# A change to a kernel

A Trainium2 kernel in Tile. Each change is traced through the code before it is run; then its result is given, and at the end why.

## The inputs

From the reference program:

~~~python
D_MODEL = 1024
BATCH = 1
SEQ = 512
DEPTH = 1
GRID_W = 64
CTX_LEN = 256
EPS = 1e-6
N_MOD = 6
SSD_EXPAND = 2
D_SSD = SSD_EXPAND * D_MODEL
SSD_HEADDIM = 64
SSD_HEADS = D_SSD // SSD_HEADDIM
SSD_GROUPS = 4
SSD_HPG = SSD_HEADS // SSD_GROUPS
SSD_STATE = 128
SSD_CONV = 3
SSD_CHUNK = 128
D_BC = SSD_GROUPS * SSD_STATE
D_XBC = D_SSD + 2 * D_BC
DT_MIN = 1e-3
DT_MAX = 1e-1
ATT_HEADS = 16
ATT_KV_HEADS = 4
ATT_GROUP = ATT_HEADS // ATT_KV_HEADS
ATT_HEADDIM = 64
WINDOW = 128
ATT_BLOCK = 128
D_Q = ATT_HEADS * ATT_HEADDIM
D_KV = ATT_KV_HEADS * ATT_HEADDIM
ROPE_BASE = 10000.0
D_FF = 2816
FFN_CONV = 3
N_BRANCH = 2
Z0 = 0
XBC0 = Z0 + D_SSD
DT0 = XBC0 + D_XBC
Q0 = DT0 + 2 * SSD_HEADS
K0 = Q0 + D_Q
V0 = K0 + D_KV
G0 = V0 + D_KV
D_IN = G0 + N_BRANCH * D_MODEL
kernel_name = 'hybrid_ssd_swa_convffn_dit_block'
_drawn_inputs = setup_inputs
def setup_inputs(seed: int = 0) -> dict:
    key = jax.random.key(seed)
    ks = jax.random.split(key, 24)
    f32 = jnp.float32
    def nrm(k, shape, scale):
        return jax.random.normal(k, shape, f32) * scale
    dt0 = jnp.exp(jax.random.uniform(ks[10], (DEPTH, 2, SSD_HEADS), f32,
                                     math.log(DT_MIN), math.log(DT_MAX)))
    return {
        'x': nrm(ks[0], (BATCH, SEQ, D_MODEL), 1.0),
        'c': nrm(ks[1], (BATCH, D_MODEL), 1.0),
        'ctx': nrm(ks[2], (BATCH, CTX_LEN, D_MODEL), 1.0),
        'c_ctx': nrm(ks[3], (D_MODEL,), 1.0),
        'w_mod': nrm(ks[4], (DEPTH, D_MODEL, N_MOD * D_MODEL), 0.5 * D_MODEL ** -0.5),
        'b_mod': nrm(ks[5], (DEPTH, N_MOD * D_MODEL), 0.01),
        'norm1_g': 1.0 + nrm(ks[6], (DEPTH, D_MODEL), 0.05),
        'norm2_g': 1.0 + nrm(ks[7], (DEPTH, D_MODEL), 0.05),
        'w_in': nrm(ks[8], (DEPTH, D_MODEL, D_IN), D_MODEL ** -0.5),
        'ssd_conv_w': nrm(ks[9], (DEPTH, SSD_CONV, D_XBC), SSD_CONV ** -0.5),
        'ssd_conv_b': nrm(ks[11], (DEPTH, D_XBC), 0.01),
        'ssd_dt_bias': dt0 + jnp.log(-jnp.expm1(-dt0)),
        'ssd_a_log': jnp.log(jax.random.uniform(ks[12], (DEPTH, 2, SSD_HEADS), f32, 1.0, 16.0)),
        'ssd_d': 1.0 + nrm(ks[13], (DEPTH, SSD_HEADS), 0.1),
        'ssd_norm_g': 1.0 + nrm(ks[14], (DEPTH, D_SSD), 0.05),
        'w_o_ssd': nrm(ks[15], (DEPTH, D_SSD, D_MODEL), D_SSD ** -0.5),
        'w_o_att': nrm(ks[16], (DEPTH, D_Q, D_MODEL), D_Q ** -0.5),
        'att_sink': nrm(ks[17], (DEPTH, ATT_HEADS), 0.5),
        'w_out': nrm(ks[18], (DEPTH, D_MODEL, D_MODEL), D_MODEL ** -0.5),
        'w_up': nrm(ks[19], (DEPTH, D_MODEL, 2 * D_FF), D_MODEL ** -0.5),
        'ffn_conv_w': nrm(ks[20], (DEPTH, FFN_CONV, 2 * D_FF), FFN_CONV ** -0.5),
        'ffn_conv_b': nrm(ks[21], (DEPTH, 2 * D_FF), 0.01),
        'w_down': nrm(ks[22], (DEPTH, D_FF, D_MODEL), D_FF ** -0.5),
        'final_g': 1.0 + nrm(ks[23], (D_MODEL,), 0.05),
    }
def setup_inputs(seed=0):
    import zlib
    import numpy as np
    out = dict(_drawn_inputs(seed))
    spreads = {}
    factors = {'ctx': 3.87,
     'b_mod': 5.243,
     'norm1_g': 4.355,
     'norm2_g': 3.575,
     'ssd_conv_b': 23.441,
     'ssd_d': 55.552,
     'ssd_norm_g': 6.632,
     'att_sink': 8.0,
     'ffn_conv_b': 8.0}
    for name, (base, spread) in spreads.items():
        noise = np.random.default_rng([zlib.crc32(name.encode()), seed]).standard_normal(out[name].shape)
        drawn = base * np.exp(spread * noise) if base else spread * noise
        out[name] = __import__('jax').numpy.asarray(drawn.astype(out[name].dtype))
    for name, factor in factors.items():
        out[name] = (out[name] * factor).astype(out[name].dtype)
    return out
~~~

## The kernel

This version passes the check below. Parts that the changes do not touch are left out, as marked.

~~~python
from contextlib import ExitStack
import numpy as np
import concourse.bass as bass
import concourse.tile as tile
from concourse import bacc, bass_utils, mybir
from concourse._compat import with_exitstack
F32 = mybir.dt.float32
F32R = mybir.dt.float32r
U8 = mybir.dt.uint8
AF = mybir.ActivationFunctionType
ALU = mybir.AluOpType
AX = mybir.AxisListType
PSUM = bass.MemoryType.PSUM
DRAM = bass.MemoryType.DRAM
P = 128
D = 1024
L = 512
LC = 256
KT = D // P
EPS = 1e-6
NFF = 22
# ... lines 22 to 25 left out
V_FG = 64
# ... lines 27 to 32 left out
def raw(ap):
    return ap.bitcast(F32)
@with_exitstack
def tile_hybrid_layer(
    ctx: ExitStack,
    tc: tile.TileContext,
    xT: bass.AP,
    ctxT: bass.AP,
    cc: bass.AP,
    vecs: bass.AP,
    dta: bass.AP,
    bc: bass.AP,
    wm1: bass.AP,
    wm2: bass.AP,
    w0: bass.AP,
    wk: bass.AP,
    wv: bass.AP,
    wq: bass.AP,
    wx: bass.AP,
    wz: bass.AP,
    wg: bass.AP,
    woa: bass.AP,
    wos: bass.AP,
    wout: bass.AP,
    wup: bass.AP,
    wdn: bass.AP,
    ident_d: bass.AP,
    cos_d: bass.AP,
# ... lines 61 to 66 stand in the diff
    nc = tc.nc
    V, S, G, T = nc.vector, nc.scalar, nc.gpsimd, nc.tensor
    cpool = ctx.enter_context(tc.tile_pool(name="cpool", bufs=1))
    wpool = ctx.enter_context(tc.tile_pool(name="wpool", bufs=2))
    hpool = ctx.enter_context(tc.tile_pool(name="hpool", bufs=1))
    tpool = ctx.enter_context(tc.tile_pool(name="tpool", bufs=2))
    dpool = ctx.enter_context(tc.tile_pool(name="dpool", bufs=1, space=DRAM))
    banks_ = {}
    def psum_pools(**sizes):
        if banks_:
            banks_["s"].close()
# ... lines 78 to 87 stand in the diff
        if dbg is not None and name in dbg:
            nc.sync.dma_start(dbg[name], ap)
    def accb():
        return bank("acc")
    def misb():
        return bank("mis")
    TMP = {"ta": 3, "tb": 2, "tc": 2, "te": 2, "tm": 1}
    def tmp(tag):
        return tpool.tile([P, 512], F32, tag=tag, name=tag, bufs=TMP[tag])
    src = {}
    for i, n in enumerate((3, 3, 2)):
        src["v", i] = wv[i, :, : n * 320], n * 320
    for i in range(2):
        src["k", i] = wk[i], 1024
    for i in range(8):
        src["q", i] = wq[i], 1024
        src["oa", i] = woa[i], 1024
# ... lines 105 to 112 stand in the diff
        src["z", i] = wz[i], 1024
        src["g", i] = wg[i], 1024
    for i in range(24):
# ... lines 116 to 121 stand in the diff
        nc.sync.dma_start(r[:, :n], a)
        return r, n
    def split(r, n, hi, lo):
        S.copy(hi[:, :n], r[:, :n])
        V.tensor_tensor(lo[:, :n], r[:, :n], raw(hi[:, :n]), ALU.subtract)
    ELSEWHERE = {}
    def load(key):
        r, n = load_raw(key)
        if key[0] == "m":
            return r
        if key in ELSEWHERE:
            hi, lo = ELSEWHERE[key]()
            split(r, n, hi, lo)
            return hi, lo
        hi = wpool.tile([P, 1024], F32R, tag="whi", name="whi", bufs=2)
        lo = wpool.tile([P, 1024], F32R, tag="wlo", name="wlo", bufs=2)
        split(r, n, hi, lo)
        return hi, lo
    def run(prog, early=None):
        seq = [k for keys, _ in prog for k in keys]
        have, nload, nuse = {}, 0, 0
        for keys, fn in prog:
# ... lines 144 to 155 left out
    def gemm(targets, w, nk=KT, m=P, k0=0, first=True, last=True, ks=None):
        hi, lo = w
        for k in range(nk) if ks is None else ks:
            wh, wl = hi[:, k * m : (k + 1) * m], lo[:, k * m : (k + 1) * m]
            a, b = first and k == 0, last and k == nk - 1
            for ps, xh, xl in targets:
                T.matmul(ps, wh, xh[:, k0 + k, :], start=a, stop=False)
                T.matmul(ps, wh, xl[:, k0 + k, :], start=False, stop=False)
            for ps, xh, xl in targets:
                T.matmul(ps, wl, xh[:, k0 + k, :], start=False, stop=b)
            if BETWEEN and k % 3 == 1:
                BETWEEN.pop(0)()
    ident = cpool.tile([P, P], F32, name="ident")
    vec = cpool.tile([P, NV], F32, name="vec")
    ccs = cpool.tile([P, KT, 2], F32, name="ccs")
    bcs = cpool.tile([P, 48], F32, name="bcs")
    nsink = cpool.tile([P, 16], F32, name="nsink")
    dtv = cpool.tile([P, 2], F32, name="dtv")
    sel = cpool.tile([P, P], U8, name="sel")
    ones = cpool.tile([P, P], F32, name="ones")
    rmsc = cpool.tile([P, 2], F32, name="rmsc")
    phalf = cpool.tile([P, 4], F32, name="phalf")
    csil = cpool.tile([P, KT, 2], F32, name="csil")
    half = cpool.tile([P, NV - V_CW], F32, name="half")
    a1 = cpool.tile([P, KT, 2], F32, name="a1")
    s1 = cpool.tile([P, KT, 2], F32, name="s1")
    bp1 = cpool.tile([P, KT], F32, name="bp1")
    mod2 = cpool.tile([P, 32], F32, name="mod2")
    ta_d = dpool.tile([8, P, L], F32, name="ta_d")
    ts_d = dpool.tile([8, P, L], F32, name="ts_d")
    zs_d = dpool.tile([16, P, L], F32, name="zs_d")
    ao_d = dpool.tile([8, P, L], F32, name="ao_d")
    yz_d = dpool.tile([16, P, L], F32, name="yz_d")
# ... lines 189 to 194 stand in the diff
        return half[:, base - V_CW + i : base - V_CW + i + 1]
    def rms_sums(ps, part, nblk, c, first, last, late=False):
        for i in range(nblk):
            m = T.matmul(
                ps[:, i : i + 1], part[:, i * P : (i + 1) * P], rmsc[:, c : c + 1],
                start=first and i == 0, stop=last, skip_group_check=True,
            )
            if i == 0 and late:
                tc.keep_in_program_order(m)
    def rms_root(ps, nblk, eps):
        rs = cpool.tile([P, 4], F32, tag="rs", name="rs", bufs=2)
        ms = cpool.tile([P, 4], F32, tag="ms", name="ms", bufs=2)
        V.tensor_scalar_add(ms[:, :nblk], ps[:, :nblk], eps)
        G.tensor_tensor(rs[:, :nblk], ms[:, :nblk], phalf[:, :nblk], ALU.pow)
        return rs
    def rms_spread(rs, nblk, late=False, new=None):
        pb = (new or misb)()
        for i in range(nblk):
            m = T.transpose(pb[:, i * P : (i + 1) * P], rs[:, i : i + 1].to_broadcast([P, P]), ident)
            if i == 0 and late:
                tc.keep_in_program_order(m)
        return pb
# ... lines 217 to 219 left out
        ps = (new or misb)()
# ... lines 221 to 224 left out
        return rms_spread(rms_sums_of(parts, nblk, c, eps, new), nblk, new=new)
# ... lines 226 to 229 left out
    hlh = hpool.tile([P, KT, L], F32R, tag="hlh", name="hlh")
    hll = hpool.tile([P, KT, L], F32R, tag="hll", name="hll")
# ... lines 232 to 242 left out
    first = {}
    gates = []
    with tc.tile_pool(name="spool", bufs=1) as sp:
# ... lines 246 to 257 left out
            r = sp.tile([P, 640], F32, tag="w0", name="w0", bufs=4)
# ... lines 259 to 279 left out
        S.activation(csil, ccs, AF.Tanh, scale=0.5)
# ... lines 281 to 307 left out
        def split_w(j):
            hi = sp.tile([P, 640], F32R, tag="w0h", name="w0h", bufs=2)
            lo = sp.tile([P, 640], F32R, tag="w0l", name="w0l", bufs=2)
            split(w0_raw[j], 640, hi, lo)
            return hi, lo
        def squares(x_, q, n, ks):
            for k in ks:
                sq = tmp(("ta", "tb")[k % 2])[:, :n] if k else q
# ... lines 316 to 324 left out
        def scaled(j):
# ... lines 326 to 332 left out
        def products(j, w, h, gs=range(NG)):
            st, en = j == 0, j in (NU - 1, KT - 1)
            for a, b in ((0, 0), (0, 1), (1, 0)):
                for i in gs:
                    T.matmul(
                        pg[i], w[a][:, i * P : (i + 1) * P], h[b], start=st and a + b == 0, stop=en and a == 1,
                        skip_group_check=True,
# ... lines 340 to 357 left out
        def spread(x, n):
            r[x] = in_sbuf(rms_spread(r[x], n, new=accb), n, "r_" + x)
# ... lines 360 to 383 left out
        rows = {}
# ... lines 385 to 428 left out
    def z_step(i):
        def fn(w):
            ps = accb()
            gemm([LAT(ps)], w)
            t = tmp("tb")
            S.activation(t, ps, AF.Tanh, scale=0.5)
            o = tmp("te")
            V.scalar_tensor_tensor(o, t, 1.0, ps, ALU.add, ALU.mult)
            nc.sync.dma_start(zs_d[i], o)
        return [("z", i)], fn
    def g_step(i):
        def fn(w):
            ps = accb()
            gemm([LAT(ps)], w)
            t = tmp("tb")
            S.activation(t, ps, AF.Tanh, scale=0.5)
            nc.sync.dma_start((ts_d if i < 8 else ta_d)[i % 8], t)
        return [("g", i)], fn
    macc = {}
    def m_step(i):
        cg, kk = i // 4, i % 4
        def fn(r):
            if kk == 0:
                macc[0] = tmp("tm")
            acc = macc[0]
            for u in range(2):
                k = 2 * kk + u
                sc = csil[:, k, 0:1]
                if k == 0:
# ... lines 458 to 464 stand in the diff
                z = slice(4 * cg, 4 * cg + 4)
                V.tensor_reduce(mod2[:, z], ps.rearrange("p (c q) -> p c q", c=4), axis=AX.X, op=ALU.add)
                V.tensor_tensor(mod2[:, z], mod2[:, z], vec[:, V_BMOD + 16 + 4 * cg : V_BMOD + 20 + 4 * cg], ALU.add)
        return [("m", i)], fn
    a2pool = ExitStack()
    a2p = a2pool.enter_context(tc.tile_pool(name="a2pool", bufs=1, reuse_waits="tile"))
    att_pool = ExitStack()
    attp = att_pool.enter_context(tc.tile_pool(name="attpool", bufs=1, side="right", reuse_waits="tile"))
    att = attp.tile([P, 8, L], F32, name="att")
# ... lines 474 to 478 left out
    def rope_swap(ps, sw, i, scale):
        d, s = ((0, 32), (32, 0), (64, 96), (96, 64))[i]
        S.activation(sw[d : d + 32, :], ps[s : s + 32, :], AF.Copy, scale=scale)
    def rope_cos(ps, scale):
        r = tmp("tb")
        V.scalar_tensor_tensor(r, ps, scale, cosb, ALU.mult, ALU.mult)
# ... lines 485 to 505 left out
    def k_step(t):
        def fn(w):
            pl, pc = accb(), accb()
            gemm([LAT(pl)], w)
            gemm([CTX(pc)], w)
            r, rc = rope(pl, -0.125), tmp("tc")
            S.activation(rc[:, :LC], pc[:, :LC], AF.Copy, scale=-0.125)
            for x, z in ((r, KL), (rc, KC)):
                k_high(x, t, z)
                k_low(x, t, z)
            k_double(t)
        return [("k", t)], fn
    Q, F = {}, {}
# ... lines 519 to 522 left out
    def q_low(r, t):
        q = Q[2 * t], Q[2 * t + 1]
        lo = tmp("tc").bitcast(F32R)
# ... lines 526 to 549 left out
    def q_step(t):
        def fn(w):
            ps = accb()
            gemm([LAT(ps)], w)
            q_split(ps, t)
# ... lines 555 to 558 left out
    psum_pools(acc=(2, 1), score=(1, 2), pt=(3, 1), po=(1, 1))
# ... lines 560 to 566 left out
    NEXT = {"PE": 0.0, "ACT": 0.095, "DVE": 0.083}
    def plan():
        todo = {e: sorted((a for a in ATOMS.values() if a["engine"] == e), key=lambda a: a["rank"]) for e in NEXT}
        left = {e: sum(not a["late"] for a in q) for e, q in todo.items()}
        free, last, order = {"PE": 0.0, "ACT": 1.9, "DVE": 1.0}, dict.fromkeys(NEXT, (0.0, True)), []
# ... lines 572 to 618 left out
    def block_atoms(n, turned):
        j, b = divmod(n, 4)
        k0, k1 = max(b - 1, 0) * P, min(b + 2, 4) * P
# ... lines 622 to 730 left out
    def product_atoms(g, key, accs):
        kind, t = key
# ... lines 733 to 752 left out
        def rope_part(f):
            scale = -0.125 if kind == "k" else 1.0
# ... lines 755 to 784 left out
        last, late = "G%s.7" % G_, g >= OLD
# ... lines 786 to 839 left out
    def tables():
        d, prev = {}, []
        def op(name, engine, cost, fn, needs=None, rank=2e7):
            atom("D" + name, engine, cost, ["D" + n for n in (prev[-1:] if needs is None else needs)], rank, fn, late=True)
            prev.append(name)
        def rows(a, x):
            return 64 * a + 32 * x, 64 * a + 32 * x + 32
        def begin():
# ... lines 848 to 851 left out
            d["tb"] = cpool.tile([P, 256], F32, name="tb")
# ... lines 853 to 929 left out
    def table_turns(d, turned):
# ... lines 931 to 936 left out
        def put(n, o):
# ... lines 938 to 941 left out
            for i, z in enumerate(o()):
                S.copy(z, ps[:, : z.shape[1], i, :] if n == "dt" else ps[:, : z.shape[1], :, i, :])
# ... lines 944 to 946 left out
        ):
            g = len(turned)
            turned.append("D" + n)
            atom("TD" + n, "PE", 0.33, ["D" + x, "l" + turned[g - 3]], -1.0, lambda n=n, m=m: turn(n, m), load=0.055, late=True)
            atom("lD" + n, "ACT", 0.6, ["TD" + n], -1.0, lambda n=n, o=o: put(n, o), late=True)
    def split_atoms():
        def put(k, x):
            if x[k] is None:
                x[k] = attp.tile([P, L], F32R, tag="q", name="q", bufs=7)
            if x is atth:
                S.copy(x[k], att[:, k, :])
            else:
                V.tensor_tensor(x[k], att[:, k, :], raw(atth[k]), ALU.subtract)
        for k in range(8):
            r = 16e3 + k if k > 5 else 12100 + 400 * k
            done = ["f%d" % (4 * (k // 2) + b) for b in range(4)]
            old = ["S%d.3" % (7, 7, 7, 11, 11, 11, 15, 15)[k]]
# ... lines 964 to 969 stand in the diff
    OLD = len(BESIDE)
    BESIDE += [("oa", i) for i in range(2, 6)] + [("z", 14)] + [("oa", i) for i in range(6, 8)]
    RAW = []
    fill = [z_step(i) for i in range(16)] + [g_step(i) for i in range(NG, 16)]
    n2, n3 = 15, 26
    turned, accs = turn_atoms(), []
    for n in range(16):
        block_atoms(n, turned)
    split_atoms()
    for g, key in enumerate(BESIDE):
        product_atoms(g, key, accs)
# ... lines 981 to 986 stand in the diff
            if not a["late"]:
                a["emit"]()
        a2pool.close()
        apool.close()
        tabp = bpool.enter_context(tc.tile_pool(name="tabp", bufs=1, reuse_waits="tile"))
        TX, TU = (tabp.tile([P, 4, 2, 32], F32, name=n) for n in ("TX", "TU"))
        TD = tabp.tile([P, 6, 2, 32], F32, name="TD")
        TT = tabp.tile([P, 4, 32], F32, name="TT")
        eT = tabp.tile([P, 64, 4], F32, name="eT")
        ep = epool.enter_context(tc.tile_pool(name="epool", bufs=1, reuse_waits="tile"))
# ... lines 997 to 999 left out
    psum_pools(mis=(5, 1), acc=(3, 1))
    epool.close()
    att_pool.close()
    bp = bpool.enter_context(tc.tile_pool(name="bpool", bufs=1, reuse_waits="tile"))
    def conv_half(ps, n, base_w, base_b, i, stride, o):
        S.activation(o[:, :n], ps[:, :n], AF.Identity, scale=hcol(base_w, stride + i), bias=hcol(base_b, i))
        V.scalar_tensor_tensor(o[:, 1:n], ps[:, 0 : n - 1], hcol(base_w, i), o[:, 1:n], ALU.mult, ALU.add)
        V.scalar_tensor_tensor(o[:, 0 : n - 1], ps[:, 1:n], hcol(base_w, 2 * stride + i), o[:, 0 : n - 1], ALU.mult, ALU.add)
    def conv_silu(ps, n, i, o):
        a = tmp("ta")
# ... lines 1010 to 1028 left out
    def proj_steps(g):
# ... lines 1030 to 1051 left out
        def x_fn(ct, w):
# ... lines 1053 to 1057 left out
            for pp, n, dst in ((pl, L, d["xs"]), (pc, LC, d["xsc"])):
                xl = tmp("tc")
# ... lines 1060 to 1074 left out
    def square(late=True):
# ... lines 1076 to 1079 left out
        else:
            tag = "th" if late or len(F["ssq"]) % 4 == 0 else "E"
            sq = bp.tile([P, 512], F32, tag=tag, name="sq", bufs=3 if tag == "E" else 1)
# ... lines 1083 to 1087 left out
    def ssd_steps(g):
# ... lines 1089 to 1105 left out
        def states():
# ... lines 1107 to 1119 left out
            def first():
# ... lines 1121 to 1134 left out
        def chunk_in(c):
# ... lines 1136 to 1146 left out
            tok = slice(c * P, (c + 1) * P)
            T.matmul(cb[:, :P], d["BT"][:, tok], d["CT"][:, tok], start=True, stop=True)
            cbd = bp.tile([P, 1], F32, tag="cbd", name="cbd", bufs=2)
            junk = bp.tile([P, P], F32, tag="junk", name="junk", bufs=1)
# ... lines 1151 to 1156 left out
            for q in range(2):
                E = bp.tile([P, 4, P], F32, tag="E", name="E", bufs=3)
# ... lines 1159 to 1170 left out
        def chunk_out(c):
            xs, y, coef = d["xs"], d["y"], d["coef"]
            tok = slice(c * P, (c + 1) * P)
# ... lines 1174 to 1235 left out
    cp = c1pool.enter_context(tc.tile_pool(name="c1pool", bufs=1, reuse_waits="tile"))
    ldt = [cp.tile([P, L], F32, name="ld%d" % i) for i in range(3)]
    yh, yl = [None] * 4, [None] * 4
# ... lines 1239 to 1242 left out
            t = tmp("ta") if k < 3 else ldt[k % 3] if k % 6 < 3 else cp.tile([P, L], F32, tag="ld", name="ld", bufs=3)
# ... lines 1244 to 1247 left out
    mh = hpool.tile([P, 8, L], F32R, tag="hlh", name="mh")
    ml = hpool.tile([P, 8, L], F32R, tag="hll", name="ml")
# ... lines 1250 to 1258 left out
        V.scalar_tensor_tensor(ts, ts, 1.0, F["rs"], ALU.add, ALU.mult)
# ... lines 1260 to 1270 left out
    def os_first(x):
        def fn(*w):
            if x == 0:
                F["os"] = accb(), accb()
            else:
                rows = [merge_rows(o) for o in range(2)]
            first = [(0, o, range(4)) for o in range(2)] if x else [(0, i % 2, (i // 2,)) for i in range(8)]
            with tc.manual_schedule(engines={mybir.EngineType.PE}):
                for u, o, ks in first + [(1, o, range(4, 8)) for o in range(2)]:
                    u += 2 * x
                    gemm([(F["os"][o], yh[u], yl[u])], w[o], k0=-4 * (u % 2), first=u == 0, last=u == 3, ks=ks)
                    if u == 2 and o:
                        F["rs"] = in_sbuf(rms_spread(F["rm"], 4), 4, "r_s")
            if x == 0:
                F["rm"] = rms_sums_of([ssq], 4, 1, 4.0 * EPS, late=True)
            else:
                for o, r in enumerate(rows):
                    merge(F["os"][o], *r, o)
        return [("os", x), ("os", 2 + x)], fn
    def os_step(o):
        def fn(w0, w1):
            ts, ta, ao = merge_rows(o)
            gates(ts, ta, ao)
            ps = accb()
            for u in range(4):
                gemm([(ps, yh[u], yl[u])], (w0, w1)[u // 2], k0=-4 * (u % 2), first=u == 0, last=u == 3, ks=range(4 * (u % 2), 4 * (u % 2) + 4))
            merge(ps, ts, ta, ao, o)
        return [("os", 2 * o), ("os", 2 * o + 1)], fn
    x1 = [hpool.tile([P, 4, L], F32, tag=t, name="x1") for t in ("hch", "hcl")]
    q2 = hpool.tile([P, L], F32, name="q2")
# ... lines 1301 to 1304 left out
    HL = L // 2
    HALF = [slice(0, HL), slice(HL, L)]
    def add_square(q, x, o):
        if o == 0:
            S.activation(q, x, AF.Square)
        else:
            sq = tmp("tc")
            S.activation(sq, x, AF.Square)
            V.tensor_tensor(q, q, sq, ALU.add)
    def half_gemm(ps, xh, xl, z, w, m, k0, nk, after={}):
        wh, wl = w
        for k in range(m):
            n, c = k0 + k, slice(k * P, (k + 1) * P)
            h, l = xh[:, n, z], xl[:, n, z]
            T.matmul(ps[:, :HL], wh[:, c], h, start=n == 0, stop=False)
            T.matmul(ps[:, :HL], wh[:, c], l, start=False, stop=False)
            T.matmul(ps[:, :HL], wl[:, c], h, start=False, stop=n == nk - 1)
            if n in after:
                after[n]()
    def half_sums(pf, q, u):
        rms_sums(pf[:, 2 * u : 2 * u + 2], q[:, HALF[u]], 2, 0, u == 0, False)
    def half_squares(parts):
        r = []
        for n, x in enumerate(parts):
            r.append(tmp("te" if n > 1 else "tc")[:, :HL])
            S.activation(r[-1], x, AF.Square)
        return r
    def half_root(pf, sqs, u):
        for n, sq in enumerate(sqs):
            rms_sums(pf[:, 2 * u : 2 * u + 2], sq, 2, 0, False, n == len(sqs) - 1)
        return rms_root(pf[:, 2 * u : 2 * u + 2], 2, EPS)
    def piece_in(tag):
        def fn():
            t = cp.tile([P, 2, 1024], F32R, tag=tag, name="wlast")
            return t[:, 0, :], t[:, 1, :]
# ... lines 1340 to 1342 left out
    def out_step(o):
        def fn(w):
            xt = tmp("te")
            nc.sync.dma_start(xt, xT[o // 2, :, (o % 2) * L : (o % 2 + 1) * L])
            ps = accb()
            gemm([(ps, mh, ml)], w)
            if o == 0:
                V.tensor_scalar_mul(g1h, mod2[:, 0:8], 0.5)
            xo = x1[o // 4][:, o % 4, :]
            V.scalar_tensor_tensor(xo, ps, g1h[:, o : o + 1], xt, ALU.mult, ALU.add)
            add_square(q2, xo, o)
        return [("out", o)], fn
    def out_last(*w):
# ... lines 1356 to 1358 left out
        pf = F["pf"] = misb()
        F["r2"] = []
        def root():
            F["rs2"] = half_root(pf, F["sq2"], 0)
        def spread():
            F["r2"].append(rms_spread(F["rs2"], 2))
        with tc.manual_schedule(engines={mybir.EngineType.PE}):
            for u, z in enumerate(HALF):
                for i in range(3):
                    after = {}
                    if u == 1:
                        after = {0: {5: root}, 1: {4: spread}}.get(i, {})
                    if i == 2:
                        after[2] = lambda u=u: half_sums(pf, q2, u)
                    ps = accb()
                    half_gemm(ps, mh, ml, z, w[i], 8, 0, 8, after)
                    x = x1[1][:, 1 + i, z]
                    V.scalar_tensor_tensor(x, ps[:, :HL], g1h[:, 5 + i : 6 + i], xt[i][:, z], ALU.mult, ALU.add)
                F["sq2"] = half_squares([x1[1][:, 1 + i, z] for i in range(3)])
    h2h, h2l = mh, ml
    def norm2_k(k, u):
        a, s, z = a2[:, k : k + 1], mod2[:, 8 + k : 9 + k], HALF[u]
        xr = tmp("tb")[:, :HL]
        V.scalar_tensor_tensor(xr, x1[k // 4][:, k % 4, z], a, F["r2"][u][:, :HL], ALU.mult, ALU.mult)
        S.activation(h2h[:, k, z], xr, AF.Identity, bias=s)
        if k % 2:
            t = tmp("ta")[:, :HL]
            S.activation(t, xr, AF.Identity, bias=s)
# ... lines 1387 to 1397 stand in the diff
        th = tmp("tb")
# ... lines 1399 to 1415 stand in the diff
            pa, pb = accb(), accb()
            if t == 0:
                with tc.manual_schedule(engines={mybir.EngineType.PE}):
                    def product(ps, w, k, u):
                        c, z, st, en = slice(k * P, (k + 1) * P), HALF[u], u == 0 and k == 0, k == KT - 1
                        for v, y in ((0, h2h), (1, h2h), (0, h2l)):
                            T.matmul(
                                ps[:, z], w[v][:, c], y[:, k, z],
                                start=st and v == 0 and y is h2h, stop=en and y is h2l, skip_group_check=True,
                            )
                    for k in range(KT):
                        norm2_k(k, 0)
                        if k == 2:
                            F["rs2"] = half_root(F["pf"], F["sq2"], 1)
                        if k == 5:
                            F["r2"].append(rms_spread(F["rs2"], 2))
                        product(pa, wa, k, 0)
                        product(pb, wb, k, 0)
                    for k in range(KT):
                        norm2_k(k, 1)
                        product(pa, wa, k, 1)
                        product(pb, wb, k, 1)
# ... lines 1438 to 1504 stand in the diff
        + [os_first(0), ([], lambda: y_split(range(12, 16))), os_first(1)]
        + weave([os_step(o) for o in range(2, 8)], msteps[8:18])
        + weave([out_step(o) for o in range(5)], msteps[18:24])
# ... lines 1508 to 1515 stand in the diff
    n = len(cols) // P
    k = w.shape[0] // P
    return np.ascontiguousarray(w[:, cols].reshape(k, P, n, P).transpose(2, 1, 0, 3).reshape(n, P, k * P))
def _per_channel(v):
    return v.reshape(-1, P).T
def pack(
    x, c, ctx, c_ctx, w_mod, b_mod, norm1_g, norm2_g, w_in, ssd_conv_w, ssd_conv_b, ssd_dt_bias, ssd_a_log, ssd_d,
    ssd_norm_g, w_o_ssd, w_o_att, att_sink, w_out, w_up, ffn_conv_w, ffn_conv_b, w_down, final_g,
):
    f = lambda a: np.asarray(a)
    x, c, ctx, c_ctx, w_mod, w_in = f(x), f(c), f(ctx), f(c_ctx), f(w_mod)[0], f(w_in)[0]
    w_o_ssd, w_o_att, w_out, w_up, w_down = f(w_o_ssd)[0], f(w_o_att)[0], f(w_out)[0], f(w_up)[0], f(w_down)[0]
    ca = np.ascontiguousarray
    z0, xbc0, dt0 = 0, 2048, 5120
    q0 = dt0 + 64
    k0, v0, g0 = q0 + 1024, q0 + 1280, q0 + 1536
    half = np.r_[0:16, 32:48, 16:32, 48:64]
    perm = lambda base, heads: np.concatenate([base + 64 * h + half for h in range(heads)])
    A = np.arange
    d = {}
    d["xT"] = ca(x[0].T.reshape(4, 2, P, L).transpose(0, 2, 1, 3).reshape(4, P, 2 * L))
    d["ctxT"] = ca(ctx[0].T.reshape(2, 4, P, LC).transpose(0, 2, 1, 3).reshape(2, P, 4 * LC))
    d["cc"] = ca(np.stack([c[0], c_ctx], 1).reshape(KT, P, 2).transpose(1, 0, 2))
    cw, fw = f(ssd_conv_w)[0], f(ffn_conv_w)[0]
    d["vecs"] = ca(
        np.concatenate(
            [_per_channel(f(a)) for a in (b_mod[0], norm1_g[0], norm2_g[0], final_g, ssd_norm_g[0])]
# ... lines 1543 to 1549 left out
    dta = np.stack([f(ssd_dt_bias)[0].reshape(64), f(ssd_a_log)[0].reshape(64)], 1).reshape(2, 1, 32, 2)
    d["dta"] = ca(np.repeat(dta, 2, axis=1).reshape(P, 2))
    d["bc"] = ca(np.concatenate([f(ssd_d)[0], f(att_sink)[0]]))
    d["wm1"] = ca(w_mod[:, :2048].reshape(2, 4, P, 2, KT, P).transpose(4, 0, 2, 1, 3, 5).reshape(16, P, 1024))
    d["wm2"] = ca(w_mod[:, 2048:].reshape(4, 2, P, 8, 512).transpose(3, 0, 2, 1, 4).reshape(8, 4, P, 1024))
    d["wq"] = _cols(w_in, perm(q0, 16))
    d["wk"] = _cols(w_in, perm(k0, 4))
    vdt = ca(w_in[:, np.r_[v0:g0, dt0:q0]].reshape(KT, P, 320).transpose(1, 0, 2)).reshape(P, KT * 320)
    d["wv"] = ca(np.pad(vdt, ((0, 0), (0, 320))).reshape(P, 3, 960).transpose(1, 0, 2))
    d["w0"] = ca(w_in[:, g0 : g0 + 640].reshape(KT, P, 640))
    d["wx"] = _cols(w_in, A(xbc0, dt0))
    d["wz"] = _cols(w_in, A(z0, xbc0))
    d["wg"] = _cols(w_in, A(g0, g0 + 2048))
    d["woa"] = _cols(w_o_att, A(1024))
# ... lines 1564 to 1570 stand in the diff
    ang = np.concatenate([(t // 64).astype(np.float32)[None] * inv[:, None], (t % 64).astype(np.float32)[None] * inv[:, None]])
    cos, sin = np.cos(ang).astype(np.float32), np.sin(ang).astype(np.float32)
    d["cos_d"] = ca(np.tile(cos, (4, 1)))
    d["sin_d"] = ca(np.tile(np.concatenate([-sin, sin]), (2, 1)))
    qq, kk = np.arange(P)[:, None], np.arange(384)[None]
    win = np.where((kk >= qq) & (kk <= qq + 256), 0.0, -NEG).astype(np.float32)
# ... lines 1577 to 1590 stand in the diff
~~~

## The check

Each version is built for the chip and then run in the instruction-level simulator with its race detector on. The run must end, and the outputs must be finite and agree with the reference within bounds. A version can fail by a data race, a semaphore race, a deadlock, NaN or inf, wrong values, a read of memory that it has not written, or a refusal by the build. The simulator fills memory that was never written with NaN and refuses most reads of bytes that still belong to an earlier tile. Tile gives a tile its slot at its first write; tiles of one tag take their slots in the order in which the code first writes them, while other ready work may be reordered; a deadlock over slots is found when the kernel is built.

## Change 1, to the kernel above

~~~diff
--- before.py
+++ after.py
@@ -61,6 +61,8 @@
     sin_d: bass.AP,
     win_d: bass.AP,
     sel_d: bass.AP,
+    bm: bass.AP,
+    fg: bass.AP,
     out: bass.AP,
     dbg=None,
 ):
@@ -78,10 +80,10 @@
         s = banks_["s"] = ExitStack()
         for name, (n, w) in sizes.items():
             pool = s.enter_context(tc.tile_pool(name="p" + name, bufs=n, space=PSUM, reuse_waits="tile"))
-            banks_[name] = pool, w
+            banks_[name] = pool, w, name
     def bank(name):
-        pool, w = banks_[name]
-        return pool.tile([P, 512 * w], F32, tag=name, name=name)
+        pool, w, tag = banks_[name]
+        return pool.tile([P, 512 * w], F32, tag=tag, name=tag)
     psum_pools(acc=(3, 1), mis=(5, 1))
     ctx.callback(lambda: banks_["s"].close())
     def dump(name, ap):
@@ -105,8 +107,6 @@
         src["out", i] = wout[i], 1024
         for u in range(2):
             src["os", 2 * i + u] = wos[i, :, u * 1024 : (u + 1) * 1024], 1024
-        for u, n in ((0, 8), (1, 8), (2, 6)):
-            src["dn", 3 * i + u] = wdn[i, :, u * 1024 : u * 1024 + n * P], n * P
         for u in range(4):
             src["m", 4 * i + u] = wm2[i, u], 1024
     for i in range(16):
@@ -116,6 +116,7 @@
         src["x", i] = wx[i], 1024
     for i in range(2 * NFF):
         src["up", i] = wup[i], 1024
+    src["dn", 0] = wdn[3, 0], 1024
     def load_raw(key):
         a, n = src[key]
         r = wpool.tile([P, 1024], F32, tag="raw", name="wraw", bufs=3)
@@ -189,6 +190,8 @@
     cs_d = dpool.tile([64, L], F32, name="cs_d")
     dt_d = dpool.tile([64, L + LC], F32, name="dt_d")
     tt_d = dpool.tile([64, 4], F32, name="tt_d")
+    wt_d = dpool.tile([4, 6, P, 1040], F32, name="wt_d")
+    sp_d = dpool.tile([3, 6, P, 2, 2, 256], F32, name="sp_d")
     def col(base, i):
         return vec[:, base + i : base + i + 1]
     def hcol(base, i):
@@ -458,7 +461,11 @@
                     V.tensor_scalar_mul(acc, r[:, 0:512], sc)
                 else:
                     V.scalar_tensor_tensor(acc, r[:, u * 512 : u * 512 + 512], sc, acc, ALU.mult, ALU.add)
-            if kk == 3:
+            if kk == 3 and cg > 5:
+                ps = misb()
+                T.matmul(ps, ones, acc, start=True, stop=True)
+                V.tensor_tensor(F["g2"][cg - 6], ps, F["g2"][cg - 6], ALU.add)
+            elif kk == 3:
                 ps = misb()
                 for c in range(4):
                     T.transpose(ps[:, c * P : (c + 1) * P], acc[:, c * P : (c + 1) * P], ident)
@@ -964,6 +971,16 @@
             atom("ah%d" % k, "ACT", 0.587, done + old + (["al4"] if k == 5 else []), r, lambda k=k: put(k, atth))
             old = ["S15.0"] if k == 5 else []
             atom("al%d" % k, "DVE", 0.687, ["ah%d" % k] + old, r, lambda k=k: put(k, attl))
+    def weight_sums():
+        n = 0
+        for dst, at, add in ((0, 0, False), (1, 3, False), (0, 1, True), (1, 1, True), (2, None, False), (2, 0, True), (3, None, False), (3, 2, True)):
+            for g in range(6):
+                x = wt_d[{2: 1, 3: 2}[dst], g, :, :1024] if at is None else wdn[at, g]
+                if add:
+                    i = nc.gpsimd.dma_start(wt_d[dst, g, :, :1024], x, accum_op=ALU.add)
+                else:
+                    i = nc.gpsimd.dma_start(wt_d[dst, g, :, :1024], x)
+                tc.keep_in_program_order(i)
     NP_ = 7
     BESIDE = [("q", 2), ("q", 3), ("z", 0), ("z", 1), ("k", 1), ("q", 4), ("z", 2), ("z", 3), ("q", 5), ("z", 4)]
     BESIDE += [("q", 6), ("z", 5), ("z", 6), ("q", 7)] + [("z", i) for i in range(7, 14)] + [("oa", 0), ("oa", 1)]
@@ -981,6 +998,7 @@
     table_turns(tables(), turned)
     order = plan()
     RAW.append(load_raw(BESIDE[0]))
+    weight_sums()
     bpool, epool = ExitStack(), ExitStack()
     with tc.manual_schedule(engines={mybir.EngineType.PE, mybir.EngineType.Activation, mybir.EngineType.DVE}):
         for a in order:
@@ -1387,11 +1405,15 @@
             G.tensor_tensor(h2l[:, k, z], t, raw(h2h[:, k, z]), ALU.subtract)
         else:
             V.scalar_tensor_tensor(h2l[:, k, z], xr, s, raw(h2h[:, k, z]), ALU.add, ALU.subtract)
+    NP2 = NFF // 2
     def close_c1():
         c1pool.close()
-        c2pool = ctx.enter_context(tc.tile_pool(name="c2pool", bufs=1, reuse_waits="tile"))
-        F["h"] = c2pool.tile([P, NFF, L], F32R, name="fh")
-        F["l"] = c2pool.tile([P, NFF, L], F32R, name="fl")
+        c2 = F["c2"] = ctx.enter_context(tc.tile_pool(name="c2pool", bufs=1, reuse_waits="tile"))
+        for n in ("xh", "xl", "yh", "yl"):
+            F[n] = c2.tile([P, 2, NP2, HL], F32R, tag=n, name="f" + n)
+        F["g2"] = [hpool.tile([P, L], F32, tag=t, name="g2") for t in ("q2", "rbc4")]
+        for c in range(2):
+            nc.sync.dma_start(F["g2"][c], bm[c].partition_broadcast(P))
     def up_first(pa, pb, t):
         a = tmp("ta")
         conv_half(pa, L, V_FW, V_FB, t, 44, a)
@@ -1399,17 +1421,43 @@
         S.activation(th, a, AF.Tanh)
         V.scalar_tensor_tensor(a, th, 1.0, a, ALU.add, ALU.mult)
         return a
+    def r2_(a):
+        return a.rearrange("p (u n) -> p u n", u=2)
+    def kept(x, h, l, p):
+        S.copy(F[h][:, :, p, :], r2_(x))
+        V.tensor_tensor(F[l][:, :, p, :], r2_(x), raw(F[h][:, :, p, :]), ALU.subtract)
+    def pair_operands(a, b, p):
+        g, j = divmod(p, 2)
+        a11, a21, a12, a22 = a[:, HALF[0]], a[:, HALF[1]], b[:, HALF[0]], b[:, HALF[1]]
+        hi, lo, n = (tpool.tile([P, L], F32R, tag="te", name="te", bufs=TMP["te"]) for _ in range(3))
+        u, v = tmp("tb"), tmp("tc")
+        V.tensor_tensor(u[:, HALF[0]], a11, a21, ALU.subtract)
+        V.tensor_tensor(u[:, HALF[1]], u[:, HALF[0]], a22, ALU.add)
+        V.tensor_tensor(v[:, HALF[0]], a12, u[:, HALF[1]], ALU.subtract)
+        V.tensor_tensor(v[:, HALF[1]], a21, a22, ALU.subtract)
+        kept(u, "xh", "xl", p)
+        kept(v, "yh", "yl", p)
+        S.copy(hi, b)
+        V.tensor_tensor(lo, b, raw(hi), ALU.subtract)
+        for i, x in enumerate((hi, lo)):
+            nc.sync.dma_start(sp_d[1:3, g, :, j, i, :].rearrange("u p n -> p u n"), raw(r2_(x)))
+        S.activation(n[:, HALF[0]], a11, AF.Copy, scale=-1.0)
+        V.scalar_tensor_tensor(n[:, HALF[1]], a11, -1.0, raw(n[:, HALF[0]]), ALU.mult, ALU.subtract)
+        nc.sync.dma_start(sp_d[0, g, :, j, :, :], raw(r2_(n)))
     def up_second(a, pb, t):
         b = tmp("tc")
         i = NFF + t
         S.activation(b, pb, AF.Identity, scale=col(V_FW, 44 + i), bias=col(V_FB, i))
         V.scalar_tensor_tensor(b[:, 1:], pb[:, :-1], col(V_FW, i), b[:, 1:], ALU.mult, ALU.add)
         V.scalar_tensor_tensor(b[:, :-1], pb[:, 1:], col(V_FW, 88 + i), b[:, :-1], ALU.mult, ALU.add)
-        V.tensor_tensor(a, a, b, ALU.mult)
-        S.copy(F["h"][:, t, :], a)
-        V.tensor_tensor(F["l"][:, t, :], a, raw(F["h"][:, t, :]), ALU.subtract)
+        if t % 2 == 0:
+            F["even"] = F["c2"].tile([P, L], F32, tag="even", name="even")
+            V.tensor_tensor(F["even"], a, b, ALU.mult)
+        else:
+            V.tensor_tensor(a, a, b, ALU.mult)
+            pair_operands(F["even"], a, t // 2)
     def far_piece():
-        return tuple(F[n][:, NFF - 2 : NFF, :].rearrange("p a b -> p (a b)") for n in ("h", "l"))
+        return tuple(F["c2"].tile([P, 1024], F32R, tag="ww", name="ww", bufs=2) for _ in range(2))
     ELSEWHERE["up", 1] = far_piece
     def up_step(t):
         def fn(wa, wb):
@@ -1438,67 +1486,148 @@
                 a = up_first(pa, pb, t)
             else:
                 gemm([(pa, h2h, h2l)], wa)
+                if t == NFF - 1:
+                    prepared(1)
                 a = up_first(pa, pb, t)
                 gemm([(pb, h2h, h2l)], wb)
             up_second(a, pb, t)
         return [("up", t), ("up", NFF + t)], fn
-    q3 = hpool.tile([P, L], F32, tag="q2", name="q3")
-    def down_step(o):
-        def fn(*w):
-            ps = accb()
-            for i, n in ((0, 8), (1, 8), (2, 6)):
-                gemm([(ps, F["h"], F["l"])], w[i], nk=n, k0=8 * i, first=i == 0, last=i == 2)
-            xo = x1[o // 4][:, o % 4, :]
-            V.scalar_tensor_tensor(xo, ps, mod2[:, 24 + o : 25 + o], xo, ALU.mult, ALU.add)
-            add_square(q3, xo, o)
-        return [("dn", 3 * o + i) for i in range(3)], fn
-    def down_last(*w):
-        pf = misb()
-        for u in range(2):
-            half_sums(pf, q3, u)
-        scaled, r = {}, {}
-        def finish(u):
-            z = HALF[u]
-            r3 = rms_spread(r["s"], 2)
-            if u:
-                r3s = tmp("tc")[:, :HL]
-                S.copy(r3s, rms_spread(r["s"], 2)[:, :HL])
-            for i, cs in enumerate(((0, 1), (2, 3), (4, 5), (6, 7))):
-                for c in cs:
-                    x = x1[c // 4][:, c % 4, z]
-                    if u and c in scaled:
-                        G.tensor_tensor(x, scaled[c], r3s, ALU.mult)
-                    else:
-                        V.scalar_tensor_tensor(x, x, col(V_FG, c), r3[:, :HL], ALU.mult, ALU.mult)
-                n, c = len(cs), cs[0]
-                (S if i % 2 else nc.sync).dma_start(
-                    out[c * P : (c + n) * P, z].rearrange("(a p) t -> p a t", a=n), x1[c // 4][:, c % 4 : c % 4 + n, z]
-                )
-                if c == 0:
-                    yield
-        def root():
-            r["s"] = half_root(pf, r["sq"], 0)
-        def spread():
-            r["f"] = finish(0)
-            next(r["f"])
-        def add(u):
-            xo = x1[1][:, 3, HALF[u]]
-            V.scalar_tensor_tensor(xo, ps[u][:, :HL], mod2[:, 31:32], xo, ALU.mult, ALU.add)
-            r["sq"] = half_squares([xo])
-        for i, c in enumerate((4, 5)):
-            scaled[c] = tmp("te")[:, :HL]
-            S.activation(scaled[c], x1[1][:, c % 4, HALF[1]], AF.Copy, scale=col(V_FG, c))
-        ps = [accb(), accb()]
+    ORDER = ("p3", "p1", "p7", "p6", "p2", "p5", "p4")
+    WEIGHT = {"p1": wdn[0], "p2": wdn[2], "p3": wdn[3], "p5": wt_d[0], "p7": wt_d[1], "p6": wt_d[2], "p4": wt_d[3]}
+    KEPT = {"p7": ("x", 0), "p6": ("x", 1), "p3": ("y", 0), "p5": ("y", 1)}
+    SENT = {"p1": 0, "p2": 1, "p4": 2}
+    ITEMS = [(n, g) for n in ORDER for g in range(6)]
+    AHEAD = 4
+    READY = {}
+    def pairs(g):
+        return 2 if g < 5 else 1
+    def prepared(i):
+        n, g = ITEMS[i]
+        w = 512 * pairs(g)
+        r = wpool.tile([P, 1024], F32, tag="raw", name="wraw", bufs=3)
+        nc.sync.dma_start(r[:, :w], WEIGHT[n][g, :, :w])
+        if i % 5 < 2:
+            hi, lo = (wpool.tile([P, 1024], F32R, tag=t, name=t, bufs=2) for t in ("whi", "wlo"))
+        else:
+            hi, lo = (F[t][:, i % 5 - 2, :] for t in ("wa", "wb"))
+        split(r, w, hi, lo)
+        READY[i] = hi, lo
+        operand(i)
+    def operand(i):
+        n, g = ITEMS[i]
+        if n in SENT:
+            if n != "p1":
+                x = F["ring"][:, i % 4]
+            elif g % 4 < 2:
+                x = F["c2"].tile([P, 2, 2, HL], F32R, tag="ww", name="ww", bufs=2)
+            else:
+                x = F["wa" if g % 4 == 2 else "wb"][:, 3, :].rearrange("p (a b c) -> p a b c", a=2, b=2)
+            nc.sync.dma_start(raw(x[:, : pairs(g)]), sp_d[SENT[n], g, :, : pairs(g)])
+            READY[i] += (lambda j: (x[:, j, 0, :], x[:, j, 1, :])),
+        else:
+            k, u = KEPT[n]
+            READY[i] += (lambda j: (F[k + "h"][:, u, 2 * g + j, :], F[k + "l"][:, u, 2 * g + j, :])),
+    def down(w0):
+        one_pool()
+        F["wa"], F["wb"] = (hpool.tile([P, 4, 1024], F32R, tag=t, name="dnw") for t in ("hlh", "hll"))
+        READY[0] = w0
+        operand(0)
+        ss3 = bp1.rearrange("p (t c) -> p t c", t=4)
+        def block(i, bank, t, first, last):
+            hi, lo, x = READY[i]
+            n, g = ITEMS[i]
+            for j in range(pairs(g)):
+                h, l = x(j)
+                z, r = slice(512 * j, 512 * j + 512), tok(t)
+                T.matmul(bank[t], h[:, r], hi[:, z], start=first and g == 0 and j == 0, stop=False, skip_group_check=True)
+                T.matmul(bank[t], l[:, r], hi[:, z], start=False, stop=False, skip_group_check=True)
+                T.matmul(bank[t], h[:, r], lo[:, z], start=False, stop=last and g == 5, skip_group_check=True)
+        def product(n, bank, first, last):
+            i0 = 6 * ORDER.index(n)
+            seq = [(g, t) for g in range(6) for t in range(2)]
+            if n == "p4":
+                seq = seq[:8] + [(g, t) for t in range(2) for g in range(4, 6)]
+            for g, t in seq:
+                if t == 0:
+                    for k in range(i0 + g, i0 + g + AHEAD):
+                        if 1 < k < len(ITEMS) and k not in READY:
+                            if ITEMS[k] == ("p2", 0):
+                                space()
+                            prepared(k)
+                block(i0 + g, bank, t, first, last)
+        def snap(banks, tag):
+            r = []
+            for t in range(2):
+                s = tmp(tag)
+                S.copy(s, banks[t])
+                r.append(s)
+            return r
+        def space():
+            F["ring"] = F["c2"].tile([P, 2, NP2, HL], F32R, tag="xl", name="ring").rearrange("p a b c -> p (a b c)")
+            F["ring"] = F["ring"][:, : 4 * 1024].rearrange("p (r a b c) -> p r a b c", r=4, a=2, b=2)
+            F["fg"] = F["c2"].tile([P, 2, NP2, HL], F32, tag="xh", name="fgb").rearrange("p a b c -> p (a b c)")[:, :D]
+            nc.sync.dma_start(F["fg"], fg.partition_broadcast(P))
+        TB = []
+        def rows(t, c):
+            if len(TB) < 2:
+                TB.append(accb())
+            b = F["tb"] = 1 - F.get("tb", 1)
+            for o in range(4):
+                T.transpose(TB[b][:, o * P : (o + 1) * P], x1[c][:, o, tok(t)], ident)
+            return TB[b]
+        XO = {}
+        def update(t, c, y, x):
+            V.tensor_tensor(y, y, F["g2"][c], ALU.mult)
+            V.tensor_tensor(y, y, x, ALU.add)
+            junk = tmp("tm")
+            S.activation(junk, y, AF.Square, accum_out=ss3[:, t, c : c + 1])
+            XO[t, c] = y
+        def finish(t):
+            rs = cpool.tile([P, 4], F32, tag="rs", name="rs", bufs=2)[:, :1]
+            ms = cpool.tile([P, 4], F32, tag="ms", name="ms", bufs=2)[:, :1]
+            V.tensor_tensor(ms, ss3[:, t, 0:1], ss3[:, t, 1:2], ALU.add)
+            V.tensor_scalar(ms, ms, 1.0 / D, EPS, ALU.mult, ALU.add)
+            G.tensor_tensor(rs, ms, phalf[:, 0:1], ALU.pow)
+            for c in range(2):
+                y, z = XO[t, c], slice(512 * c, 512 * c + 512)
+                V.scalar_tensor_tensor(y, y, rs, F["fg"][:, z], ALU.mult, ALU.mult)
+                (S if c else nc.sync).dma_start(out[tok(t), z], y)
         with tc.manual_schedule(engines={mybir.EngineType.PE}):
-            for u, i in ((0, 0), (1, 0), (0, 1), (0, 2), (1, 1), (1, 2)):
-                half_gemm(ps[u], F["h"], F["l"], HALF[u], w[i], (8, 8, 6)[i], 8 * i, NFF, {11: root, 17: spread} if u else {})
-                if i == 2:
-                    add(u)
-            for _ in r["f"]:
-                pass
-            r["s"] = half_root(pf, r["sq"], 1)
-            for _ in finish(1):
-                pass
+            f_ = [accb(), accb()]
+            product("p3", f_, True, True)
+            f = snap(f_, "ta")
+            m = [accb(), accb()]
+            product("p1", m, True, True)
+            sa = snap(m, "tb")
+            h = [accb(), accb()]
+            product("p7", h, True, True)
+            hs = snap(h, "tc")
+            product("p6", m, False, True)
+            sb = snap(m, "te")
+            e = [accb(), accb()]
+            product("p2", e, True, True)
+            x = [rows(t, 0) for t in range(2)]
+            for t in range(2):
+                V.tensor_tensor(sa[t], e[t], sa[t], ALU.subtract)
+                update(t, 0, sa[t], x[t])
+            product("p5", m, False, True)
+            for t in range(2):
+                V.tensor_tensor(f[t], m[t], f[t], ALU.add)
+                update(t, 1, f[t], rows(t, 1))
+                V.tensor_tensor(hs[t], m[t], hs[t], ALU.subtract)
+                update(2 + t, 1, hs[t], rows(2 + t, 1))
+                finish(t)
+            x = [rows(2 + t, 0) for t in range(2)]
+            product("p4", h, False, True)
+            for t in range(2):
+                V.tensor_tensor(sb[t], h[t], sb[t], ALU.subtract)
+                update(2 + t, 0, sb[t], x[t])
+                finish(2 + t)
+    def one_pool():
+        psum_pools(acc=(8, 1))
+        banks_["mis"] = banks_["acc"]
+    def tok(t):
+        return slice(t * P, t * P + P)
     run(
         [([], lambda: y_split(range(12)))]
         + fill[n3:]
@@ -1508,8 +1637,7 @@
         + [([], vectors)]
         + [([("out", o) for o in (5, 6, 7)], out_last), ([], close_c1)]
         + weave([up_step(t) for t in range(NFF)], msteps[24:])
-        + [down_step(o) for o in range(7)]
-        + [([("dn", 21 + i) for i in range(3)], down_last)],
+        + [([("dn", 0)], down)],
         early=("g", 15),
     )
 def _cols(w, cols):
@@ -1564,7 +1692,8 @@
     d["wos"] = _cols(w_o_ssd, A(1024))
     d["wout"] = _cols(w_out, A(1024))
     d["wup"] = _cols(w_up, A(2 * NFF * P))
-    d["wdn"] = _cols(w_down, A(1024))
+    wd = np.pad(w_down.reshape(11, 2, P, 2, 512), ((0, 1), (0, 0), (0, 0), (0, 0), (0, 0)))
+    d["wdn"] = ca(wd.reshape(6, 2, 2, P, 2, 512).transpose(2, 4, 0, 3, 1, 5).reshape(4, 6, P, 1024))
     d["ident_d"] = np.eye(P, dtype=np.float32)
     inv = (10000.0 ** (-np.arange(0, 32, 2, dtype=np.float32) / np.float32(32))).astype(np.float32)
     t = np.arange(L)
@@ -1577,14 +1706,16 @@
     zero = np.zeros((P, 256), np.float32)
     d["win_d"] = np.concatenate([zero, win, zero], axis=1)
     d["sel_d"] = (np.arange(P)[:, None] > np.arange(P)[None]).astype(np.float32)
+    d["bm"] = ca(f(b_mod)[0, 5120:6144].reshape(2, 512))
+    d["fg"] = ca(f(final_g))
     return d
 def kernel(**inputs):
     arrays = pack(**inputs)
     nc = bacc.Bacc("TRN2", target_bir_lowering=False, num_devices=1)
     aps = {k: nc.dram_tensor(k, a.shape, mybir.dt.from_np(a.dtype), kind="ExternalInput").ap() for k, a in arrays.items()}
-    out = nc.dram_tensor("out", (D, L), F32, kind="ExternalOutput").ap()
+    out = nc.dram_tensor("out", (L, D), F32, kind="ExternalOutput").ap()
     with tile.TileContext(nc) as tc:
         tile_hybrid_layer(tc, out=out, **aps)
     nc.finalize()
     res = bass_utils.run_bass_kernel_spmd(nc, [arrays], core_ids=[0])
-    return np.ascontiguousarray(res.results[0]["out"].T)[None]
+    return np.ascontiguousarray(res.results[0]["out"])[None]
~~~

### Trace

1. Hunks in order.
- New inputs `bm`, `fg`; `banks_` entries gain a tag; `src["dn", 0]` replaces 24 entries.
- DRAM tiles `wt_d` [4,6,P,1040] and `sp_d` [3,6,P,2,2,256].
- `m_step` with cg 6, 7 goes through a `ones` matmul into `F["g2"]`.
- `weight_sums` issues 48 gpsimd DMAs.
- `close_c1` makes `xh, xl, yh, yl`, plus g2 under tags `q2` and `rbc4`.
- `pair_operands`, `up_second` and `far_piece` use tags `te`, `tb`, `tc`, `even`, `ww`.
- `down` replaces `down_step`/`down_last`: eight `acc` banks, tags `hlh`, `hll`, ring in `xl`, `fg` in `xh`.
- The host packs `wdn`, and out becomes (L, D).

2. Weight layout. `wd` pads 11 pairs to 12. The transpose gives (parity, column half, g, P, j, 512), so wdn[0..3] are B11, B12, B21, B22. Groups hold 2,2,2,2,2,1 pairs, 11 in all; the padded pair is never multiplied.

3. `weight_sums`. wt0 = B11+B12 and wt1 = B22+B12. wt2 copies wt1 (`{2: 1, 3: 2}[dst]`) and adds B11; wt3 copies wt2 and adds B21. An accumulate reads its destination, and the Trainium skill's DMA page says nothing holds those bytes, so each must wait for the earlier DMA's semaphore. All go through tile `wt_d` on identical ranges, so Tile draws that dependency. Accumulate belongs on GpSimd, and dtypes are F32 on both sides: legal.

4. Do the seven products give the result? u = (a11−a21, a11−a21+a22), v = (a12−u1, a21−a22). The codes are:
- p1 = −a11·B11
- p2 = a12·B21
- p3 = v0·B22
- p7 = u0·wt1
- p6 = u1·wt2
- p5 = v1·wt0
- p4 = a22·wt3

C11 = p2−p1 matches `e[t] - sa[t]`. For C12, p1+p6+p5+p3: the B11 coefficient is −a11+u1+v1 = 0. B12 gives u1+v1 = a11. B22 gives u1+v0 = a12. Correct.
C22 = p1+p6+p5−p7: B12 gives u1+v1−u0 = a21, B22 gives u1−u0 = a22, B11 gives 0. Correct.
C21 = p7+p4−(p1+p6): B11 gives a22+a11−u1 = a21, B21 gives a22, B12 gives u0+a22−u1 = 0 and B22 the same. Correct.

5. `sp_d` layout. `sp_d[1:3, g, :, j, i, :]` receives b's token halves u and piece i (hi, lo); the read takes `[P, pairs, 2, 256]`, and `x[:, j, 0, :]` is hi. Slot 0 holds n: first half −a11 rounded, second −a11 minus that. g = 5 writes j = 0 only and reads `: pairs(g)` = 1. Nothing unwritten is read.

6. Tag `te` has 2 buffers, yet hi, lo, n are three tiles. n's first write follows the two DMAs that last read hi and lo, so it takes hi's slot once the first DMA is done. No cycle. `even` (one buffer) is written at t = 0, read in t = 1, and written anew at t = 2.

7. Prefetch. `prepared(1)` in t = 21 takes a `whi`/`wlo` slot; ("dn",0) takes the other, whichever comes first in code. Both need only up weights to finish. At block 0 items 2, 3 are prepared; at block 2 item 5, whose slot frees after block 0 or 1. Item 7 overwrites `wa[:,0]`, prepared at block 4, after block 2 was traced. In general item b+3 replaces item b−2. At the end k stops at 41. p4's altered order only moves (4,0),(5,0) before (4,1),(5,1), when nothing remains to prepare.
`F["wa"]` and `F["wb"]` are 4·1024·4 = 16384 B, equal to mh's 8·512·4. Their first writes come after all up gemms.

8. p1 operands: g = 0, 1 in `ww`, 2, 3 in `wa/wb[:,3]`, 4, 5 in `ww` again. Item 10 is prepared at block 7, after block 6 used the first `ww`; item 11 likewise after block 7. `far_piece` held both slots only until up step 1.

9. `space()` runs at block 21 for item 24, while blocks 22 and 23 of p6 still read `xl` and `xh`. Does the ring overwrite them, or block for ever? A slot is given at first write, after the old tile's release, which depends on all its accessors, blocks 22 and 23 included. Those blocks need weight items 22, 23, prepared at blocks 19 and 20, none of which depends on ring or fg. The sync queue is not in the manual set, so the waiting DMA need not stand ahead of anything p6 needs. That suspicion ends without a cycle. Ring size 4096 of 5632 elements; fg takes 1024. Ring slots go i%4: item 28 is issued at block 25 after block 24, item 36 at block 33 after block 28, item 40 at block 37 after block 36.

10. PSUM. f_, m, h, e take 8 banks; TB takes f_'s two after `snap(f_, "ta")`. p6 and p5 go onto m with start=False: no other matmul has cleared that bank, so the written bits from p1 stay set and addition holds; p4 onto h likewise. Reads of m by `snap` are ordered by Tile before p6 or p5 write. `rows` alternates TB 0/1, each reuse after a traced V read. PE never needs a later PE result.
`one_pool` aliases `mis` to `acc`; the tag field keeps the name. Every m step precedes `down`.

11. g2. wm2 groups 6, 7 cover columns 5120..6143; `ones` sums partitions and spreads to all rows, and the bias came in by DMA. `V.tensor_tensor(F["g2"], ps, F["g2"])` has one PSUM input: legal. q2's last reads, in `out_last`, precede `close_c1`. The earlier use of `rbc4` is on lines left out. mod2[24:32] has no remaining printed reader.

12. Tail. `ss3` views bp1 as 4×2; finish(0) and finish(1) follow both column halves, and finish(2+t) follows c = 0. Tags: ta 2 of 3, tb 2, tc 2, te 2, tm 1. `rs` [P,1] scales y, fg multiplies, and out[tok, z] fits (512, 1024); the host no longer transposes.

13. Legality and space. DMAs into F32R slots go through `raw`, so no cast on HWDGE; the bits were already rounded by the engine writes to hi, lo, n. Whether the builder accepts a DMA as producer of F32R operands is something the Trainium skill does not say. c2pool goes from 90112 to 90112+2048+8192 = 100352 B; the other pools are partly unseen, so no total forms.

14. Forecast: no fault followed to the end. The riskiest access is the ring over `xl`, closed by release after all accessors of that tile. Residual risks are space (+10 KiB) and a builder check on F32R fed by DMA. A pass is expected.

Verdict before the run: it passes the check (chance of passing: 75 in 100).

### Result

The version passed the check. It also gave the right result on a Trainium2 chip.

## Why change 1 passed

A near version deadlocked:

~~~text
DeadlockException: Deadlock detected!
Tile ww_11592 (needed by I-11593, InstDMACopy from kernel.py::1520) is waiting for a slot of tag 'ww' (without tag= or offset=, a tile's tag is its name) of pool 'c2pool' (bufs=2); all of that tag's slots are held by ww_11556, ww_11574.
If the tiles on a line above must be live at the same time, raise bufs= for their tag or give some of them another tag.
  line 1707, in kernel: with tile.TileContext(nc) as tc:
~~~

From that version to this one (the hunks that bear on the fault; 4 others are left out):

~~~diff
--- before.py
+++ after.py
@@ -1517,5 +1517,10 @@
         n, g = ITEMS[i]
         if n in SENT:
-            x = F["c2"].tile([P, 2, 2, HL], F32R, tag="ww", name="ww", bufs=2)
+            if n != "p1":
+                x = F["ring"][:, i % 4]
+            elif g % 4 < 2:
+                x = F["c2"].tile([P, 2, 2, HL], F32R, tag="ww", name="ww", bufs=2)
+            else:
+                x = F["wa" if g % 4 == 2 else "wb"][:, 3, :].rearrange("p (a b c) -> p a b c", a=2, b=2)
             nc.sync.dma_start(raw(x[:, : pairs(g)]), sp_d[SENT[n], g, :, : pairs(g)])
             READY[i] += (lambda j: (x[:, j, 0, :], x[:, j, 1, :])),
@@ -1542,9 +1547,11 @@
             seq = [(g, t) for g in range(6) for t in range(2)]
             if n == "p4":
-                seq = seq[:6] + [(g, t) for t in range(2) for g in range(3, 6)]
+                seq = seq[:8] + [(g, t) for t in range(2) for g in range(4, 6)]
             for g, t in seq:
                 if t == 0:
                     for k in range(i0 + g, i0 + g + AHEAD):
                         if 1 < k < len(ITEMS) and k not in READY:
+                            if ITEMS[k] == ("p2", 0):
+                                space()
                             prepared(k)
                 block(i0 + g, bank, t, first, last)
@@ -1556,4 +1563,9 @@
                 r.append(s)
             return r
+        def space():
+            F["ring"] = F["c2"].tile([P, 2, NP2, HL], F32R, tag="xl", name="ring").rearrange("p a b c -> p (a b c)")
+            F["ring"] = F["ring"][:, : 4 * 1024].rearrange("p (r a b c) -> p r a b c", r=4, a=2, b=2)
+            F["fg"] = F["c2"].tile([P, 2, NP2, HL], F32, tag="xh", name="fgb").rearrange("p a b c -> p (a b c)")[:, :D]
+            nc.sync.dma_start(F["fg"], fg.partition_broadcast(P))
         TB = []
         def rows(t, c):
~~~

The easiest place to break is the last product, `p4`. Its six operands are items 36 to 41, and its block order is partly t-major.

The near version put every sent operand in tag `ww` (bufs=2) and used `seq[:6]` followed by `for t in range(2) for g in range(3, 6)`. With `AHEAD = 4`, block (2,0) asks for item 41 while items 39 and 40 hold both slots. Item 39 is released only after block (3,1). PE is under `manual_schedule`, and that order puts (3,1) after (5,0), which reads item 41. So 41 waits for 39's slot, and 39 waits for a block behind 41's reader.

The message fits: one `ww` tile waits on two held ones. It does not say which items they are, so naming 39, 40 and 41 is likely. The ids are consistent with it: they step by 18, which is one two-pair group's 12 matmuls, a `raw` and a `ww` tile, their two DMAs and the split's two instructions. That count holds only if the near version kept the weights of items 40 and 41 in `wa` and `wb`; by the `prepared` printed here they would also take `whi` and `wlo` tiles.

Two lines prevent it here. `x = F["ring"][:, i % 4]` gives `p4` four places: item 40 reuses item 36's, and item 41 reuses item 37's. `seq[:8]` finishes group 3 in both halves before (5,0). Either looks sufficient alone (not run). The rule, that a slot frees only after all the tile's accessors, comes from Tile's release model and the message.

The trace in hindsight. Steps 7 to 9 decide the outcome: step 7 sees that `p4`'s order moves only among groups 4 and 5, and step 9 recounts the ring, with "item 40 at block 37 after block 36". The trace did not put the two together as the slot cycle that `p4`'s half-by-half order invites; it named the ring over `xl` as the riskiest access instead, which closes as it says. The pass settles the doubts of step 13: the builder accepted F32R operands fed by DMA, and the space fits. It also settles step 11's `rbc4`, whose earlier use is on left-out lines. Step 3's order among accumulating DMAs rested on Tile drawing the dependency; the simulator pass and the correct chip run are consistent with it.

To carry over. When operands are prefetched into a tag with few slots and the PE order is fixed, check that each slot's last reader comes before the first reader of the tile waiting for that slot, especially where the block order is changed for one product.
